# A change to a kernel

A Trainium2 kernel in raw Bass. Each change is traced through the code before it is run; then its result is given, and at the end why.

## The inputs

From the reference program:

~~~python
D_MODEL = 1024
BATCH = 1
SEQ = 256
DEPTH = 1
DEC_BATCH = 8
DEC_SEQ = 8
PAST_LEN = 2048
PAGE_SIZE = 128
CHUNK = 128
A_GROUPS = 8
A_GROUP_DIM = D_MODEL // 8
A_WIDTH = A_GROUPS * A_GROUP_DIM
POOL_WINDOWS = (2, 4, 8, 16)
POOL_GROUPS = len(POOL_WINDOWS)
POOL_GROUP_DIM = D_MODEL // 8
POOL_WIDTH = POOL_GROUPS * POOL_GROUP_DIM
POOL_HIST = max(POOL_WINDOWS) - 1
MEM_LEN = 256
MEM_HEADS = 4
MEM_HEAD_DIM = D_MODEL // 8
MEM_WIDTH = MEM_HEADS * MEM_HEAD_DIM
N_BRANCHES = 3
OFF_P = 2 * A_WIDTH
OFF_Q = OFF_P + POOL_WIDTH
OFF_G = OFF_Q + MEM_WIDTH
C_IN = OFF_G + N_BRANCHES * D_MODEL
N_EXPERTS = 32
TOP_K = 4
D_FF = D_MODEL
SWIGLU_LIMIT = 7.0
SWIGLU_ALPHA = 1.702
EXPERT_BLOCK = 128
LN_EPS = 1e-5
DN_ALPHA = (2 * DEPTH) ** 0.25
DN_BETA = (8 * DEPTH) ** -0.25
kernel_name = 'gated_hybrid_chunkmlp_pool_memattn_moe'
~~~

The reference program's inputs, by name, type and shape:

~~~text
x_prompt: float32 [1, 256, 1024]
x_sample: float32 [8, 8, 1024]
state_pool: float32 [1, 8, 15, 512]
cache_mem_k: float32 [1, 8, 256, 4, 128]
cache_mem_v: float32 [1, 8, 256, 4, 128]
mem_prompt: float32 [1, 256, 1024]
w_in: float32 [1, 1024, 6144]
b_in: float32 [1, 6144]
ln_v_g: float32 [1, 1024]
ln_v_b: float32 [1, 1024]
w_s: float32 [1, 8, 128, 128]
b_s: float32 [1, 8, 128]
w_a_out: float32 [1, 1024, 1024]
w_pool: float32 [1, 4, 128, 128]
ls_pool: float32 [1, 512]
w_b_out: float32 [1, 512, 1024]
w_mk: float32 [1, 1024, 512]
w_mv: float32 [1, 1024, 512]
w_m_out: float32 [1, 512, 1024]
w_o: float32 [1, 1024, 1024]
ln1_g: float32 [1, 1024]
ln1_b: float32 [1, 1024]
w_r: float32 [1, 1024, 32]
b_r: float32 [1, 32]
w1: float32 [1, 32, 1024, 2048]
b1: float32 [1, 32, 2048]
w2: float32 [1, 32, 1024, 1024]
b2: float32 [1, 32, 1024]
ln2_g: float32 [1, 1024]
ln2_b: float32 [1, 1024]
~~~

## The kernel

This version passes the check below. Parts that the changes do not touch are left out, as marked.

~~~python
from contextlib import ExitStack
import concourse.bass as bass
from concourse import mybir
F32 = mybir.dt.float32
F32R = mybir.dt.float32r
BF16 = mybir.dt.bfloat16
I32 = mybir.dt.int32
ALU = mybir.AluOpType
ACT = mybir.ActivationFunctionType
AX = mybir.AxisListType
P = 128
D = 1024
KD = D // P
HALF = D // 2
SEQ, NB, LS = 256, 8, 8
T = SEQ + NB * LS
ROWS = [128, 128, 64]
# ... lines 18 to 21 left out
NE, TOPK = 32, 4
CAP = 64
PASSES = T // CAP
SCALE = float(P) ** -0.5
# ... lines 26 to 69 left out
TILES = {key: n for n, key in enumerate(head_tiles())}
# ... lines 71 to 79 left out
def build(nc, a, o):
    ctx = ExitStack()
    with ctx:
        def sem(name):
            return ctx.enter_context(nc.semaphore(name))
# ... lines 85 to 90 left out
        def at(name, shape, off, dt=F32):
            return nc.alloc_sbuf_tensor_at(name, shape, dt, offset=off)
# ... lines 93 to 123 left out
        x_lo = at("x_lo", [P, 3, D], rC, F32R)
        rD = region(10240)
        xT_hi = at("xT_hi", [P, KD, T], rD, F32R)
# ... lines 127 to 133 stand in the diff
        mkT = at("mkT", [P, HEADS, MEM], rE + 8192)
        kTs = at("kTs", [P, NB, 2, MEM], rE)
        QSTEP = NB * LS + LS
# ... lines 137 to 139 left out
        b2x = at("b2x", [3 * NE, D], rE + 8192)
        x_hi = at("x_hi", [P, 3, D], rE, F32R)
# ... lines 142 to 165 left out
        xg = at("xg", [P, KD, 2, CAP], rJ)
# ... lines 167 to 179 left out
        ident = small("ident", [P, P])
# ... lines 181 to 187 left out
        selcol = small("selcol", [3 * NE, NE + 2])
        sel = small("sel", [3 * NE, 2, CAP], BF16)
# ... lines 190 to 198 left out
        gb1 = small("gb1", [P, 2, KD])
# ... lines 200 to 226 left out
        ps = ctx.enter_context(nc.psum_tensor("ps", [P, 8, 512], F32))
        slot_full = [sem(f"slot_full{i}") for i in range(HR)]
        big_full = [sem(f"big_full{i}") for i in range(BIGS)]
        spare_full = sem("spare_full")
        slot_free = sem("slot_free")
        bank_full = [sem(f"bank_full{i}") for i in range(8)]
        bank_free = [sem(f"bank_free{i}") for i in range(8)]
        x_in = [sem(f"x_in{tt}") for tt in range(3)]
        bias_in, vparam_in, const_in, ws_in, hist_in, ln_in, b1_in, b2_in = (sem(n) for n in (
            "bias_in", "vparam_in", "const_in", "ws_in", "hist_in", "ln_in", "b1_in", "b2_in"))
        cv_out, mkv_out, pout_out, hist_out, y_out = (sem(n) for n in (
            "cv_out", "mkv_out", "pout_out", "hist_out", "y_out"))
        consts, ops_pool, ops_dve = sem("consts"), sem("ops_pool"), sem("ops_dve")
        first_low = sem("first_low")
        w_high, w_low, x_high, mem_high, a_high, a_low, o_high, yb_high, h_high = (sem(n) for n in (
            "w_high", "w_low", "x_high", "mem_high", "a_high", "a_low", "o_high", "yb_high", "h_high"))
        gb1_in, ones_ready, wr_ready, quad_sum_ready = (sem(n) for n in ("gb1_in", "ones_ready", "wr_ready", "quad_sum_ready"))
        v_norm, wsT_ready, a_ready = (sem(n) for n in ("v_norm", "wsT_ready", "a_ready"))
        var_ready, std_ready, rstd_ready = sem("var_ready"), sem("std_ready"), sem("rstd_ready")
        sm_max, sm_done, qmask_ready, d_ready, h_added = (sem(n) for n in (
            "sm_max", "sm_done", "qmask_ready", "d_ready", "h_added"))
        norm2_ready = sem("norm2_ready")
        x1_left, x1_right, y_left, y_right, right_normal = (sem(n) for n in (
            "x1_left", "x1_right", "y_left", "y_right", "right_normal"))
        lg_ready, ge_ready, mask_ready, ebias_ready, npass_ready = (sem(n) for n in (
# ... lines 252 to 259 stand in the diff
            "sg_ready", "act_ready", "act_turned", "actT_ready"))
        last_done, last_added = sem("last_done"), sem("last_added")
        y_done, y_left_out, y_right_out, part_done, part_added = (sem(n) for n in (
            "y_done", "y_left_out", "y_right_out", "part_done", "part_added"))
        def bank(*key):
            return ps[:, TILES[key] % 8, :]
# ... lines 266 to 271 left out
        def copied(*key):
            return bank_free[TILES[key] % 8], TILES[key] // 8 + 1
# ... lines 274 to 295 left out
        BIAS = {k: v // P for k, v in OFF.items()}
        LS_COL = 48
# ... lines 298 to 308 left out
            return wcols(a[w], 256 * i)
        block = ctx.enter_context(nc.Block())
        def gate_used(n):
# ... lines 312 to 317 stand in the diff
        def norm_half(link, buf, tt, side, g, b):
            r, c = slice(0, ROWS[tt]), slice(HALF * side, HALF * side + HALF)
            v = buf[r, tt, c]
            link(nc.vector.scalar_tensor_tensor(out=v, in0=v, scalar=mv[r, tt, 0:1], in1=g[r, c],
# ... lines 322 to 327 stand in the diff
                 bank("x1T", tt, h)[:, 0:4 * m].rearrange("p (k t) -> p k t", k=4)).then_inc(*frees("x1T", tt, h))
        @block.sync
        def _(sp):
# ... lines 331 to 378 left out
            sp.wait_ge(ebias_ready, 1)
# ... lines 380 to 396 left out
            passes = sp.value_load(npass[0:1, 0:1], min_val=1, max_val=PASSES)
# ... lines 398 to 404 left out
            for h in range(2):
                sp.dma_start(o["y_s"][:, HALF * h:HALF * h + HALF], y2[64 * h:64 * h + 64, :]).then_inc(y_out, 16)
# ... lines 407 to 409 left out
            for h in range(2):
                sp.wait_ge(y_left, 3 + h)
                sp.dma_start(o["y_p"][P:2 * P, HALF * h:HALF * h + HALF],
                             yacc[:, 1, HALF * h:HALF * h + HALF]).then_inc(y_out, 16)
            sp.wait_ge(y_out, 80)
        @block.gpsimd
        def _(pool):
# ... lines 417 to 425 left out
            select(ident[:, :], ALU.not_equal, 1.0, 0, [[-1, P]], 1).then_inc(consts, 1)
# ... lines 427 to 442 left out
            pool.iota(slotj_i[:, :], [[1, CAP]], base=1, channel_multiplier=0).then_inc(consts, 1)
# ... lines 444 to 464 left out
            pool.tensor_tensor(channels(ring_lo[:, 0, :], 1), channels(ring[:, 0, :], 1),
                               channels(w_hi[:, 0, :], 1).bitcast(F32), ALU.subtract).then_inc(w_low, 1)
            lows(*SPLITS[at_v + 1:at_mk])
            pool.wait_ge(*copied("ws", 0))
            pool.wait_ge(*copied("ws", 1))
# ... lines 470 to 477 left out
            for m in range(2):
                pool.wait_ge(*copied("mv", m))
            pool.dma_start(o["mv"].rearrange("(m p) c -> p m c", m=2), mvp[:, :, :]).then_inc(mkv_out, 16)
            for m in range(2):
                pool.wait_ge(*copied("mkp", m))
            pool.dma_start(o["mk"].rearrange("(m p) c -> p m c", m=2), mkp[:, :, :]).then_inc(mkv_out, 16)
            lows(*SPLITS[at_gate:at_gate + 2])
            pool.wait_ge(*copied("pout", 0))
# ... lines 486 to 503 left out
            def right_half(nth, buf, tt, g, b):
                r, c = slice(0, ROWS[tt]), slice(HALF, D)
                pool.wait_ge(right_normal, nth)
                link(pool.tensor_tensor(buf[r, tt, c], buf[r, tt, c], g[r, c], ALU.mult))
                return pool.tensor_tensor(buf[r, tt, c], buf[r, tt, c], b[r, c], ALU.add)
            pool.wait_ge(*full(*last_use("wo", 3)))
            for tt in (2, 0):
                r = slice(0, ROWS[tt])
# ... lines 512 to 519 stand in the diff
            pool.wait_ge(pout_out, 32)
            pool.wait_ge(hist_out, 16)
        @block.scalar
        def _(act):
# ... lines 524 to 527 left out
            def high(*key):
# ... lines 529 to 532 left out
                act.copy(w_hi[:, i % 2, :], slot(*key)).then_inc(w_high, 1)
            def high_after(*key):
                high(*SPLITS[SPLITS.index(key) + 2])
            for k in range(KD):
                act.wait_ge(*full("xT", k))
                act.copy(xT_hi[:, k, :], bank("xT", k)[:, 0:T]).then_inc(x_high, 1)
# ... lines 539 to 544 left out
            def normal_right(nth, buf, tt, done):
                r = slice(0, ROWS[tt])
                act.wait_ge(rstd_ready, nth)
                act.activation(buf[r, tt, HALF:D], buf[r, tt, HALF:D], ACT.Identity, bias=shift[r, tt:tt + 1],
                               scale=rstd[r, tt:tt + 1]).then_inc(done, 1)
            act.wait_ge(*copied("bias", 0))
            for c in range(KD):
                act.wait_ge(*full("v", c))
                act.activation(vT[:, c, :], bank("v", c)[:, 0:T], ACT.Gelu_apprx_tanh,
                               bias=bT[:, BIAS["v"] + c:BIAS["v"] + c + 1]).then_inc(*frees("v", c))
                if c % 2:
                    high_after("v", c // 2)
            for c in range(KD):
                act.wait_ge(*full("u", c))
                act.activation(uT[:, c, :], bank("u", c)[:, 0:T], ACT.Gelu_apprx_tanh,
                               bias=bT[:, BIAS["u"] + c:BIAS["u"] + c + 1]).then_inc(*frees("u", c))
# ... lines 561 to 574 left out
            for g in range(GA):
                act.wait_ge(a_ready, g + 1)
                act.copy(aT_hi[:, g, :], uT[:, g, :]).then_inc(a_high, 1)
# ... lines 578 to 580 left out
            for i in range(2):
                act.wait_ge(*full("mkp", i))
                act.copy(mkp[:, i, :], bank("mkp", i)).then_inc(*frees("mkp", i))
            for h in range(HEADS):
                act.wait_ge(*full("q", h))
                act.activation(qT[:, h, :], bank("q", h)[:, 0:T], ACT.Identity,
                               bias=bT[:, BIAS["q"] + h:BIAS["q"] + h + 1]).then_inc(*frees("q", h))
                if h % 2:
                    high_after("q", h // 2)
            for g in range(PG):
                act.wait_ge(*full("p", g))
                act.activation(pcur[:, g, :], bank("p", g)[:, 0:T], ACT.Identity,
                               bias=bT[:, BIAS["p"] + g:BIAS["p"] + g + 1]).then_inc(*frees("p", g))
            for h in range(HEADS):
                act.wait_ge(sm_max, h + 1)
                for lt in range(2):
                    j = 2 * h + lt
                    ins = act.activation(Pp[:, h, lt, :], bank("sc", h)[:, lt * MEM:(lt + 1) * MEM], ACT.Exp,
                                         bias=nmx[:, j:j + 1], scale=SCALE, accum_out=ssum[:, j:j + 1])
                ins.then_inc(*frees("sc", h))
            for hp in range(2):
# ... lines 602 to 606 left out
                act.activation(Ps[:, hp, :], bank("ss", hp)[:, 0:MEM], ACT.Exp, bias=nmx[:, 8 + hp:9 + hp],
                               scale=SCALE, accum_out=ssum[:, 8 + hp:9 + hp]).then_inc(*frees("ss", hp))
            for kind, h in (("pt", 0), ("pt", 1), ("o", 0), ("pt", 2), ("o", 1), ("pt", 3), ("o", 2), ("o", 3)):
# ... lines 610 to 613 left out
                else:
                    act.copy(oT_hi[:, h, 0:SEQ], bank("o", h)[:, 0:SEQ]).then_inc(o_high, 1)
            act.wait_ge(*full("sv", 0))
            act.copy(sov[:, 0, :], bank("sv", 0)).then_inc(*frees("sv", 0))
            for i in range(2):
                high_after("p", i)
            def gate(kind, c, n):
# ... lines 621 to 623 left out
                act.activation(gbuf[:, n % 4, :], bank(kind, c)[:, 0:T], ACT.Sigmoid,
                               bias=bT[:, BIAS[kind] + c:BIAS[kind] + c + 1]).then_inc(*frees(kind, c))
# ... lines 626 to 630 left out
            for g in range(PG):
                act.wait_ge(*full("yb", g))
                act.activation(ybT_hi[:, g, :], bank("yb", g)[:, 0:T], ACT.Copy,
                               scale=bT[:, LS_COL + g:LS_COL + g + 1]).then_inc(yb_high, 1)
            for gk, wk, first in (("gB", "wb", KD), ("gM", "wm", 2 * KD)):
                for i in range(2):
# ... lines 637 to 642 left out
                    if wk == "wm":
                        for c in range(4 * i, 4 * i + 4):
                            act.wait_ge(h_added, KD + c + 1)
                            act.copy(hT_hi[:, c, :], bank("wm", c)[:, 0:T]).then_inc(h_high, 1)
                    if (wk, i) != ("wm", 0):
                        high_after(wk, i)
            for i in range(2):
                high_after("wo", i)
            def halve(tt):
# ... lines 652 to 658 stand in the diff
            root(5, 0)
            normal_right(5, x, 0, x1_right)
            halve(0)
            root(6, 1)
            normal_right(6, x, 1, x1_right)
            for tt, h in ((2, 0), (2, 1), (1, 1)):
# ... lines 665 to 699 stand in the diff
                    r = slice(64 * h, 64 * h + 64)
                    act.copy(to[r, :], ln2[r, i, HALF * h:HALF * h + HALF]).then_inc(norm2_ready, 1)
            pair(0, 0)
            with act.Fori(1, PAIRS) as i:
                pair(0, i)
            act.wait_ge(npass_ready, 1)
# ... lines 706 to 713 stand in the diff
                        pair(q, i)
            root(7, 2)
            root(8, 0)
            act.wait_ge(rstd_ready, 7)
            act.activation(yacc[:, 0, HALF:D], yacc[:, 0, HALF:D], ACT.Identity, bias=shift[:, 0:1],
                           scale=rstd[:, 0:1]).then_inc(right_normal, 1)
            root(9, 1)
        @block.vector
        def _(dve):
# ... lines 723 to 727 left out
            def moments(tt, parts, nth):
                r = slice(0, ROWS[tt])
                link(dve.bn_aggr(mv[r, tt, :], stats[r, tt, 0:parts, :].rearrange("p c s -> p (c s)")))
                dve.tensor_scalar(rstd[r, tt:tt + 1], mv[r, tt, 1:2], EPS, None, ALU.add).then_inc(var_ready, 1)
# ... lines 732 to 735 left out
            def inverse(tt, nth):
# ... lines 737 to 739 left out
                dve.tensor_scalar(shift[r, tt:tt + 1], mv[r, tt, 0:1], rstd[r, tt:tt + 1], -1.0,
                                  ALU.mult, ALU.mult).then_inc(rstd_ready, 1)
# ... lines 742 to 753 left out
            dve.tensor_tensor(channels(ring_lo[:, 0, :], 0), channels(ring[:, 0, :], 0),
                              channels(w_hi[:, 0, :], 0).bitcast(F32), ALU.subtract).then_inc(first_low, 1)
            dve.wait_ge(*full("bias", 0))
            dve.tensor_copy(bT[:, :], bank("bias", 0)[:, 0:52]).then_inc(*frees("bias", 0))
# ... lines 758 to 778 left out
            for nth, tt in enumerate(TILE_ORDER):
                r = slice(0, ROWS[tt])
                for h in range(2):
                    dve.wait_ge(*copied("vt", tt, h))
# ... lines 783 to 793 left out
            for i in range(4):
                dve.wait_ge(mem_high, i + 1)
                two = slice(2 * i, 2 * i + 2)
                dve.tensor_tensor(memT_lo[:, two, :], bank("mem", i).rearrange("p (k m) -> p k m", k=2),
                                  memT_hi[:, two, :].bitcast(F32), ALU.subtract).then_inc(*frees("mem", i))
            dve.wait_ge(*full("bd", 0))
            dve.tensor_tensor(bd[:, :, :], bank("bd", 0)[0:64, :].rearrange("p (g t) -> p g t", g=GA),
                              bdmask[:, :, :].rearrange("p b t -> p (b t)").unsqueeze(1)
                              .broadcast_to([NB * LS, GA, NB * LS]), ALU.mult).then_inc(*frees("bd", 0))
# ... lines 803 to 807 left out
            for g in range(GA):
# ... lines 809 to 819 left out
                dve.wait_ge(*copied("mix", g))
                dve.wait_ge(*copied("u", g))
                dve.tensor_tensor(uT[:, g, :], uT[:, g, :], tmp, ALU.mult).then_inc(a_ready, 1)
# ... lines 823 to 908 left out
            for g in range(PG):
                dve.wait_ge(*copied("p", g))
# ... lines 911 to 933 left out
            for c in range(KD):
                dve.wait_ge(*full("wa", c))
                dve.wait_ge(*copied("gA", c))
# ... lines 937 to 960 left out
            for g, w in (("gB", "wb"), ("gM", "wm")):
# ... lines 962 to 964 left out
                for c in range(KD):
                    dve.wait_ge(*full(w, c))
                    dve.wait_ge(*copied(g, c))
                    if g == "gB":
                        dve.tensor_tensor(gbuf[:, c % 4, :], bank(w, c)[:, 0:T], gbuf[:, c % 4, :], ALU.mult)\
                           .then_inc(*frees(w, c))
                        dve.wait_ge(*copied(w, c))
                        dve.tensor_tensor(hT[:, c, :], hT[:, c, :], gbuf[:, c % 4, :], ALU.add).then_inc(h_added, 1)
# ... lines 973 to 975 left out
                    dve.tensor_tensor(h, h, hT[:, c, :], ALU.add).then_inc(h_added, 1)
# ... lines 977 to 981 left out
            dve.tensor_tensor(brb[:, :], bank("rb", 0)[:, 0:NE], brb[:, :], ALU.add).then_inc(*frees("rb", 0))
            for s, tt in TOKEN_ORDER:
# ... lines 984 to 990 left out
                if (s, tt) == (0, 0):
                    dve.wait_ge(b1_in, 48)
                    three_parts(b1s, b1x).then_inc(ebias_ready, 1)
                dve.wait_ge(*copied("wo", s, tt))
# ... lines 995 to 1009 left out
            dve.wait_ge(*copied("rb", 0))
            for tt in TILE_ORDER:
                r = slice(0, ROWS[tt])
                dve.wait_ge(*full("rt", tt))
                dve.tensor_tensor(lg[r, tt, :], bank("rt", tt)[r, 0:NE], brb[r, :], ALU.add).then_inc(*frees("rt", tt))
                dve.wait_ge(*copied("rt", tt))
# ... lines 1016 to 1021 left out
            for tt in range(3):
                ins = dve.tensor_tensor_scan(ceq[:, tt, :], eq[:, tt, :], zeros32[:, :], nsel[:, tt:tt + 1],
                                             ALU.add, ALU.add)
            link(ins)
            link(dve.scalar_tensor_tensor(out=eq[:, :, :], in0=ceq[:, :, :], scalar=float(TOPK), in1=eq[:, :, :],
                                          op0=ALU.is_le, op1=ALU.mult))
# ... lines 1028 to 1035 stand in the diff
            rk = bank("rank", 0)[:, 0:4 * NE].rearrange("p (t e) -> p t e", t=4)
            dve.wait_ge(*full("rank", 0))
            dve.scalar_tensor_tensor(out=slotv[:, 0:2, 0:NE], in0=rk[:, 0:2, :], scalar=1.0, in1=mask[:, 0:2, :],
                                     op0=ALU.add, op1=ALU.mult)
            dve.scalar_tensor_tensor(out=slotv[0:64, 2, 0:NE], in0=rk[0:64, 2, :], scalar=1.0,
                                     in1=mask[0:64, 2, :], op0=ALU.add, op1=ALU.mult)
            dve.tensor_reduce(cmax[:, 0:1], rk[0:1, 3, :], AX.X, ALU.max).then_inc(*frees("rank", 0))
            dve.wait_ge(*copied("rank", 0))
            def picks(i):
                two = bass.ds(2 * i, 2)
                dve.tensor_tensor(pick[:, 0:2, :, :],
                                  slotj[:, :].unsqueeze(1).unsqueeze(1).broadcast_to([P, 2, 2, CAP]),
                                  slotv[:, 0:2, two].unsqueeze(3).broadcast_to([P, 2, 2, CAP]), ALU.is_equal)
# ... lines 1049 to 1057 stand in the diff
                dve.tensor_copy(ypair[row:row + CAP, HALF:D], ps[CAP:2 * CAP, YB, :]).then_inc(y_right_out, 1)
            def total(t):
                return y2 if t == 4 else yacc[:, t // 2, HALF * (t % 2):HALF * (t % 2) + HALF]
            def add_part(m, t):
                dve.wait_ge(part_done, 5 * m + t + 1)
# ... lines 1063 to 1069 stand in the diff
                        r = slice(0, ROWS[tt])
                        ins = dve.tensor_scalar(pickg[r, tt, par, :], slotj[r, :],
                                                slotv[r, tt, bass.ds(2 * i + par, 1)],
                                                gates[r, tt, bass.ds(2 * i + par, 1)], ALU.is_equal, ALU.mult)
                ins.then_inc(pickg_ready, 1)
                if first:
                    dve.wait_ge(x_split, 2)
                    dve.wait_ge(last_split, 2)
# ... lines 1078 to 1087 left out
                for par in range(2):
                    e = 2 * n + par
                    dve.wait_ge(up_done, e + 1)
                    dve.tensor_scalar(gm[:, :], ps[:, GB, :], SW_LIMIT, None, ALU.min).then_inc(gm_ready, 1)
# ... lines 1092 to 1095 left out
                    dve.scalar_tensor_tensor(out=act_s[:, :], in0=lin[:, :], scalar=1.0, in1=sg[:, :],
                                             op0=ALU.add, op1=ALU.mult).then_inc(act_ready, 1)
                    choose(2 * i + par + 2, par)
                    if par == 0:
                        if not first:
                            add_part(n - 1, 4)
                        right_output(e, 0)
                dve.wait_ge(pickT_turned, n + 1)
                dve.tensor_copy(pickT[:, :], ps[:, ST, 0:T]).then_inc(pickT_ready, 1)
# ... lines 1105 to 1118 stand in the diff
            link(dve.tensor_reduce(gsum[:, :], ge[:, :, :], AX.X, ALU.add))
            link(dve.reciprocal(gsum[:, :], gsum[:, :]))
            link(dve.tensor_tensor(gates[:, :, 0:NE], ge[:, :, :], gsum[:, :].unsqueeze(2).broadcast_to([P, 3, NE]),
                                   ALU.mult))
            pair(0, 0, first=True)
            with dve.Fori(1, PAIRS) as i:
                pair(0, i)
# ... lines 1126 to 1132 stand in the diff
                    dve.wait_ge(slots_moved, q)
                    picks(0)
                    with dve.Fori(0, PAIRS) as i:
                        pair(q, i)
            def last_add(t):
                nth = LAST_PARTS.index(t) + 1
                dve.wait_ge(last_done, nth)
                dve.tensor_tensor(total(t), ps[:, LAST_BANKS[t], :], total(t), ALU.add).then_inc(last_added, 1)
# ... lines 1141 to 1162 left out
            dve.scalar_tensor_tensor(out=y2, in0=y2, scalar=rstd[:, 2:3], in1=b2ln[:, :],
                                     op0=ALU.mult, op1=ALU.add).then_inc(y_left, 1)
# ... lines 1165 to 1170 left out
        def _(pe):
            def opens(*key):
                if TILES[key] >= 8:
                    pe.wait_ge(bank_free[TILES[key] % 8], TILES[key] // 8)
                return bank(*key)
            def contract(out, pairs):
                last = len(pairs) - 1
                for k, (lhsT, rhs) in enumerate(pairs):
                    ins = pe.matmul(out, lhsT, rhs, start=(k == 0), stop=(k == last))
                return ins
            def to_channels(kind, c, rhs, nk=KD):
# ... lines 1182 to 1186 left out
                for step, (w, x_part) in enumerate(((hi, 0), (hi, 1), (lo, 0))):
# ... lines 1188 to 1191 left out
                    for k in range(nk):
                        if (kind, c) == ("v", 0) and step < 2:
                            pe.wait_ge(*((x_high, k + 1), copied("xT", k))[step])
# ... lines 1195 to 1197 left out
            def to_tokens(kind, srcT, high):
# ... lines 1199 to 1202 left out
                for s, tt in TOKEN_ORDER:
# ... lines 1204 to 1206 left out
                    for j, sj in enumerate(ss):
# ... lines 1208 to 1211 left out
                        for n, (step, k) in enumerate(order):
                            if k == 0:
                                pe.wait_ge(w_high if step < 2 else w_low, SPLITS.index((kind, sj)) + 1)
                            if (s, tt) == (0, 0):
                                pe.wait_ge(*(copied("wm", k) if step == 1 else (high, k + 1)))
# ... lines 1217 to 1230 left out
            pe.transpose(opens("bias", 0)[:, 0:52], brow[:, :], ident[0:52, 0:52]).then_inc(*fills("bias", 0))
# ... lines 1232 to 1234 left out
            for tt in TILE_ORDER:
                for h in range(2):
                    out, m = opens("vt", tt, h), ROWS[tt]
                    for k in range(4):
                        pe.wait_ge(*copied("v", 4 * h + k))
# ... lines 1240 to 1332 left out
            for kind, h in (("pt", 0), ("pt", 1), ("o", 0), ("pt", 2), ("o", 1), ("pt", 3), ("o", 2), ("o", 3)):
# ... lines 1334 to 1341 left out
                else:
                    pe.wait_ge(*copied("pt", h))
                    for m in range(2):
                        pe.wait_ge(*copied("mv", m))
# ... lines 1346 to 1353 left out
            for hp in range(2):
                pe.wait_ge(*copied("pst", hp))
# ... lines 1356 to 1370 left out
            for i in range(2):
                pe.wait_ge(*copied("sv", i))
# ... lines 1373 to 1376 left out
            for g in range(PG):
                pe.wait_ge(*copied("p", g))
# ... lines 1379 to 1392 left out
            for gk, wk, rhs in (("gB", "wb", ybT), ("gM", "wm", oT)):
                for i in range(2):
                    for c in range(4 * i, 4 * i + 4):
                        to_channels(gk, c, xT)
                    for key in (("yb", c) for c in range(PG)) if wk == "wb" else (
                            ("o", 0), ("o", 1), ("o", 2), ("o", 3), ("so", 0), ("so", 1)):
                        pe.wait_ge(*copied(*key))
# ... lines 1400 to 1406 left out
            def keep_clock(out, n):
                for _ in range(n):
                    pe.matmul(out[:, 0:P], ident[:, :], ident[:, :], start=True, stop=True)
            for tt in TILE_ORDER:
                m, nth = ROWS[tt], TILE_ORDER.index(tt) + 1
                for h in range(2):
                    out = opens("x1T", tt, h)
                    pe.wait_ge((x1_left, x1_right)[h], nth)
                    for k in range(4):
                        c = HALF * h + 2 * P * (k // 2)
                        every_other = x[0:m, tt, c:c + 2 * P].rearrange("s (p k) -> s k p", k=2)[:, k % 2, :]
                        ins = pe.transpose(out[:, m * k:m * k + m], every_other, ident[0:m, 0:m])
                    ins.then_inc(*fills("x1T", tt, h))
            for part, tiles in enumerate(((2, 0), (1,))):
                cols = QUAD_COLS[part]
                out = opens("quad", part)
                for tt in tiles:
                    for h in range(2):
                        pe.wait_ge(*copied("x1T", tt, h))
# ... lines 1426 to 1429 left out
                ins.then_inc(*fills("quad", part))
            pe.wait_ge(quad_sum_ready, 1)
            for tt in TILE_ORDER:
                out = opens("rt", tt)
                pe.wait_ge(*copied("quad", 1 if tt == 1 else 0))
# ... lines 1435 to 1437 left out
            keep_clock(out, 6)
            pe.wait_ge(mask_ready, 1)
            for tt in range(4):
                m = ROWS[tt] if tt < 3 else P
                pairs = [(ones[0:ROWS[j], 0:m], mask[0:ROWS[j], j, :]) for j in range(tt)]
                if tt < 3:
# ... lines 1444 to 1465 stand in the diff
                    pe.matmul(ps[CAP * hh:CAP * hh + CAP, b, :], sel[:, par, :], b1s[:, 512 * p:512 * p + 512],
                              start=True, stop=False)
            def part(out, t):
                tt, dh = t // 2, t % 2
                if tt < 2:
                    return pe.matmul(out, pickT[:, P * tt:P * tt + P], ypair[:, HALF * dh:HALF * dh + HALF],
# ... lines 1472 to 1476 left out
            def combine_part(m, t):
# ... lines 1478 to 1483 left out
                part(ps[:, O0 + t % 2, :], t).then_inc(part_done, 1)
            def pair(q, i, first=False):
                n = q * PAIRS + i
# ... lines 1487 to 1499 stand in the diff
                            for dh in range(2):
                                pe.matmul(ps[CAP * dh:CAP * dh + CAP, YB, :], sel[:, par, :],
                                          b2s[:, 512 * dh:512 * dh + 512], start=True, stop=False)
                        if kk == 0:
                            pe.wait_ge(big_full[w1_big], 16 * (e + 1))
                        for p, (b, hh) in enumerate(UP_PARTS):
                            ins = pe.matmul(ps[CAP * hh:CAP * hh + CAP, b, :], xg[:, k, par, :],
                                            big[:, w1_big, SLOT * kk + 512 * p:SLOT * kk + 512 * p + 512],
                                            start=False, stop=(k == KD - 1))
                        if kk == 1:
# ... lines 1510 to 1522 stand in the diff
                        ins = pe.transpose(ps[:, AT, P * c:P * c + P], every_fourth, ident[:, :])
                    ins.then_inc(act_turned, 1)
                    if par == 1:
                        pe.wait_ge(pickg_ready, n + 1)
                        if not first:
# ... lines 1528 to 1535 left out
                    for j in range(2):
# ... lines 1537 to 1545 left out
                        w = w.rearrange("p (k n) -> p k n", k=4)
                        for kk in range(4):
                            for dh in range(2):
                                ins = pe.matmul(ps[CAP * dh:CAP * dh + CAP, YB, :], actT[:, kk, j, :],
# ... lines 1550 to 1565 stand in the diff
            pe.wait_ge(npass_ready, 1)
# ... lines 1567 to 1577 stand in the diff
            pe.wait_ge(y_left_out, passes * NE)
# ... lines 1579 to 1585 stand in the diff
        'ln1_b', 'w_r', 'b_r', 'w1', 'b1', 'w2', 'b2', 'ln2_g', 'ln2_b']
_OUTS = [('y_p', (SEQ, D), (1, SEQ, D)), ('y_s', (NB * LS, D), (NB, LS, D)),
         ('pool_p', (HIST, 512), (1, 1, HIST, 512)), ('pool_s', (NB, HIST, 512), (1, NB, HIST, 512)),
         ('mk', (MEM, 512), (1, 1, MEM, HEADS, P)), ('mv', (MEM, 512), (1, 1, MEM, HEADS, P)),
         ('cv', (NB * LS, D), (1, NB, LS, D))]
# ... lines 1591 to 1596 left out
    arrays, ins, outs = {}, {}, {}
# ... lines 1598 to 1601 left out
        ins[name] = nc.dram_tensor(f"in_{name}", v.shape, _mybir.dt.from_np(v.dtype), kind="ExternalInput").ap()
# ... lines 1603 to 1607 left out
~~~

## The check

Each version is built for the chip and then run in the instruction-level simulator with its race detector on. The run must end, and the outputs must be finite and agree with the reference within bounds. A version can fail by a data race, a semaphore race, a deadlock, NaN or inf, wrong values, a read of memory that it has not written, or a refusal by the build. The simulator fills memory that was never written with NaN and refuses most reads of bytes that still belong to an earlier tile. The race detector takes semaphore waits and drains, with what follows from them, as order. Queue order serves between TensorE's matmuls and transposes, except in the row-tile case below; on another engine it does not order a compute instruction's write after an earlier compute instruction's read, whatever the distance. It also counts as data races, when nothing orders them, two engines on one PSUM bank and 32-partition quadrant, reads included; two matmuls from different row tiles of one tiling mode into one bank and quadrant; and two Pool instructions in which different Q7 cores both read or both write the same 16 partitions, the cores being counted from each operand's start partition. A wait on an engine's compute instruction covers its earlier compute instructions. Most reads of SBUF or PSUM bytes last written under another tensor's name are refused, padding included.

## Change 1, to the kernel above

~~~diff
--- before.py
+++ after.py
@@ -127,7 +127,6 @@
         x1T = at("x1T", [P, KD, T], rD)
         pick = at("pick", [P, 3, 2, CAP], rD, F32R)
         pickg = at("pickg", [P, 3, 2, CAP], rD + 1536)
-        xrow = at("xrow", [P, D], rD + 3072)
         rE = region(23040)
         bvb = at("bvb", [P, 2, D], rE)
         memT_hi = at("memT_hi", [P, KD, MEM], rE + 12288, F32R)
@@ -252,8 +251,8 @@
             "lg_ready", "ge_ready", "mask_ready", "ebias_ready", "npass_ready"))
         slots_moved, pick_ready, sel_ready, pickg_ready, pickT_turned, pickT_ready = (sem(n) for n in (
             "slots_moved", "pick_ready", "sel_ready", "pickg_ready", "pickT_turned", "pickT_ready"))
-        x_halved, x_split, last_split, rows_done, rows_copied = (sem(n) for n in (
-            "x_halved", "x_split", "last_split", "rows_done", "rows_copied"))
+        x_halved, x_split, last_split, xg_first = (sem(n) for n in (
+            "x_halved", "x_split", "last_split", "xg_first"))
         xg_done, xg_ready, up_done, gm_ready, lin_ready = (sem(n) for n in (
             "xg_done", "xg_ready", "up_done", "gm_ready", "lin_ready"))
         sg_ready, act_ready, act_turned, actT_ready = (sem(n) for n in (
@@ -312,6 +311,7 @@
             return copied("wa", n) if n < KD else (h_added, n - KD + 1)
         GB, LB, XG, AT, YB, O0, ST = 0, 1, 2, 4, 5, 6, 7
         PAIRS = NE // 2
+        FIRST_BANKS = (XG, AT, O0, ST)
         LAST_PARTS = (4, 0, 1, 2, 3)
         LAST_BANKS = (AT, ST, YB, XG, O0)
         UP_PARTS = [(GB, 0), (GB, 1), (LB, 0), (LB, 1)]
@@ -322,6 +322,10 @@
                                                 op0=ALU.subtract, op1=ALU.mult))
             return nc.vector.scalar_tensor_tensor(out=v, in0=v, scalar=rstd[r, tt:tt + 1], in1=b[r, c],
                                                   op0=ALU.mult, op1=ALU.add)
+        def by_pair(v):
+            return v.rearrange("s (j p k) -> s j k p", p=P, k=2)
+        def by_chunk(v):
+            return v.rearrange("s (j k p) -> s j k p", p=P, k=2)
         def turned(copy, tt, h):
             m = ROWS[tt]
             copy(x1T[:, 4 * h:4 * h + 4, ROUTER_COL[tt]:ROUTER_COL[tt] + m],
@@ -512,8 +516,8 @@
                 pool.wait_ge(x_halved, TILE_ORDER.index(tt) + 1)
                 if tt == 0:
                     pool.wait_ge(x1_left, 3)
-                pool.tensor_tensor(x_lo[r, tt, :], x[r, tt, :], x_hi[r, tt, :].bitcast(F32), ALU.subtract)\
-                    .then_inc(x_split, 1)
+                pool.tensor_tensor(by_chunk(x_lo[r, tt, :]), by_pair(x[r, tt, :]),
+                                   by_chunk(x_hi[r, tt, :]).bitcast(F32), ALU.subtract).then_inc(x_split, 1)
             right_half(1, yacc, 0, ln2[:, 0, :], ln2[:, 1, :]).then_inc(y_right, 1)
             pool.wait_ge(cv_out, 16)
             pool.wait_ge(mkv_out, 32)
@@ -652,7 +656,7 @@
                 r = slice(0, ROWS[tt])
                 act.wait_ge(x1_left, TILE_ORDER.index(tt) + 1)
                 act.wait_ge(x1_right, TILE_ORDER.index(tt) + 1)
-                act.copy(x_hi[r, tt, :], x[r, tt, :]).then_inc(x_halved, 1)
+                act.copy(by_chunk(x_hi[r, tt, :]), by_pair(x[r, tt, :])).then_inc(x_halved, 1)
             root(4, 2)
             normal_right(4, x, 2, x1_right)
             halve(2)
@@ -665,35 +669,33 @@
                 act.wait_ge(*full("x1T", tt, h))
                 turned(act.copy, tt, h)
             halve(1)
-            def rows_gathered(g, h):
-                act.wait_ge(rows_done, 2 * g + h + 1)
-                act.copy(xrow[:, HALF * h:HALF * h + HALF], ps[:, XG + h, :]).then_inc(rows_copied, 1)
+            def spread(k, chunk):
+                return act.activation(xg[:, k, :, :].rearrange("p e c -> p (e c)"), chunk, ACT.Identity,
+                                      bias=gb1[:, 1, k:k + 1], scale=gb1[:, 0, k:k + 1])
             def gathered(g, h):
-                act.wait_ge(xg_done, 2 * g + h + 1)
+                act.wait_ge(xg_done, 2 * g + h + 4)
                 for k in range(4 * h, 4 * h + 4):
-                    ins = act.activation(xg[:, k, :, :].rearrange("p e c -> p (e c)"),
-                                         ps[:, XG + h, P * (k % 4):P * (k % 4) + P], ACT.Identity,
-                                         bias=gb1[:, 1, k:k + 1], scale=gb1[:, 0, k:k + 1])
+                    ins = spread(k, ps[:, XG + h, P * (k % 4):P * (k % 4) + P])
                 ins.then_inc(xg_ready, 1)
             def pair(q, i):
                 for par in range(2):
                     e = (q * NE + 2 * i) + par
                     act.wait_ge(gm_ready, e + 1)
                     act.activation(sg[:, :], gm[:, :], ACT.Silu, scale=SW_ALPHA).then_inc(sg_ready, 1)
-                    rows_gathered(q * (PAIRS + 1) + i + 1, par)
                     act.wait_ge(act_turned, e + 1)
                     act.activation(actT[:, :, :, :], ps[:, AT, :].rearrange("p (c h s) -> p c h s", c=4, h=2),
                                    ACT.Copy, scale=1.0 / SW_ALPHA).then_inc(actT_ready, 1)
                     if par == 1:
-                        gathered(q * (PAIRS + 1) + i + 1, 0)
+                        for h in range(2):
+                            gathered(q * (PAIRS + 1) + i + 1, h)
                     act.wait_ge(y_done, e + 1)
                     act.copy(ypair[CAP * par:CAP * par + CAP, 0:512], ps[0:CAP, YB, :]).then_inc(y_left_out, 1)
-                gathered(q * (PAIRS + 1) + i + 1, 1)
-            for h in range(2):
-                rows_gathered(0, h)
-                gathered(0, h)
+            for k in (1, 3):
+                act.wait_ge(xg_done, k + 1)
+                spread(k, ps[:, FIRST_BANKS[k], 0:P]).then_inc(xg_ready, 1)
             act.wait_ge(lg_ready, 1)
             act.activation(ge[:, :, :], ge[:, :, :], ACT.Exp).then_inc(ge_ready, 1)
+            gathered(0, 1)
             act.wait_ge(ln_in, 64)
             for i, to in enumerate((g2s, b2ln)):
                 for h in range(2):
@@ -706,8 +708,6 @@
             passes = act.value_load(npass[0:1, 0:1], min_val=1, max_val=PASSES)
             with act.If(passes > 1):
                 with act.Fori(1, passes) as q:
-                    for h in range(2):
-                        rows_gathered(q * (PAIRS + 1), h)
                     for h in range(2):
                         gathered(q * (PAIRS + 1), h)
                     with act.Fori(0, PAIRS) as i:
@@ -1028,8 +1028,13 @@
             dve.tensor_tensor(mask[:, :, :], gt[:, :, :], eq[:, :, :], ALU.add).then_inc(mask_ready, 1)
             def last_lower(h):
                 c = slice(HALF * h, HALF * h + HALF)
-                dve.tensor_tensor(x_lo[:, 1, c], x[:, 1, c], x_hi[:, 1, c].bitcast(F32), ALU.subtract)\
-                   .then_inc(last_split, 1)
+                dve.tensor_tensor(by_chunk(x_lo[:, 1, c]), by_pair(x[:, 1, c]), by_chunk(x_hi[:, 1, c]).bitcast(F32),
+                                  ALU.subtract).then_inc(last_split, 1)
+            def choose(e, par):
+                dve.tensor_copy(sel[:, par, :], selcol[:, bass.ds(e, 1)].broadcast_to([3 * NE, CAP]))\
+                   .then_inc(sel_ready, 1)
+            for par in range(2):
+                choose(par, par)
             dve.wait_ge(x_halved, 3)
             last_lower(0)
             dve.wait_ge(mask_ready, 1)
@@ -1049,9 +1054,6 @@
                 dve.tensor_tensor(pick[0:64, 2, :, :], slotj[0:64, :].unsqueeze(1).broadcast_to([64, 2, CAP]),
                                   slotv[0:64, 2, two].unsqueeze(2).broadcast_to([64, 2, CAP]), ALU.is_equal)\
                    .then_inc(pick_ready, 1)
-            def choose(e, par):
-                dve.tensor_copy(sel[:, par, :], selcol[:, bass.ds(e, 1)].broadcast_to([3 * NE, CAP]))\
-                   .then_inc(sel_ready, 1)
             def right_output(e, par):
                 row = CAP * par
                 dve.wait_ge(y_done, e + 1)
@@ -1063,7 +1065,7 @@
                 dve.tensor_tensor(total(t), ps[:, O0 + t % 2, :], total(t), ALU.add).then_inc(part_added, 1)
             def pair(q, i, first=False):
                 n = q * PAIRS + i
-                dve.wait_ge(rows_done, 2 * (q * (PAIRS + 1) + i + 1))
+                dve.wait_ge(xg_done, 2 * (q * (PAIRS + 1) + i + 1) + 3)
                 picks(i + 1)
                 for par in range(2):
                     for tt in range(3):
@@ -1105,14 +1107,16 @@
                 right_output(2 * n + 1, 1)
             dve.wait_ge(pout_out, 32)
             picks(0)
-            for par in range(2):
-                choose(par, par)
             last_lower(1)
             dve.tensor_tensor(ge[:, :, :], lg[:, :, :], top8[:, :, 0:1].broadcast_to([P, 3, NE]), ALU.subtract)\
                .then_inc(lg_ready, 1)
             link(dve.tensor_scalar(late[:, :], thr[:, :], cmax[:, 0:1], None, ALU.is_lt))
             link(dve.tensor_reduce(cmax[:, 1:2], late[:, :], AX.X, ALU.add))
             dve.tensor_scalar(npass[:, :], cmax[:, 1:2], 1.0, None, ALU.add).then_inc(npass_ready, 1)
+            for k in (0, 2):
+                dve.wait_ge(xg_done, k + 1)
+                dve.tensor_scalar(xg[:, k, :, :].rearrange("p e c -> p (e c)"), ps[:, FIRST_BANKS[k], 0:P],
+                                  gb1[:, 0, k:k + 1], gb1[:, 1, k:k + 1], ALU.mult, ALU.add).then_inc(xg_first, 1)
             dve.wait_ge(npass_ready, 1)
             dve.wait_ge(ge_ready, 1)
             link(dve.tensor_tensor(ge[:, :, :], ge[:, :, :], mask[:, :, :], ALU.mult))
@@ -1126,7 +1130,7 @@
             passes = dve.value_load(npass[0:1, 0:1], min_val=1, max_val=PASSES)
             with dve.If(passes > 1):
                 with dve.Fori(1, passes) as q:
-                    dve.wait_ge(rows_done, q * (2 * PAIRS + 2))
+                    dve.wait_ge(xg_done, q * (2 * PAIRS + 2) + 3)
                     dve.tensor_scalar(slotv[:, 0:2, 0:NE], slotv[:, 0:2, 0:NE], -float(CAP), None, ALU.add)
                     dve.tensor_scalar(slotv[0:64, 2, 0:NE], slotv[0:64, 2, 0:NE], -float(CAP), None, ALU.add)\
                        .then_inc(slots_moved, 1)
@@ -1444,22 +1448,17 @@
                     pairs.append((upper[0:m, 0:m], mask[0:m, tt, :]))
                 ins = contract(out[0:m, NE * tt:NE * tt + NE], pairs)
             ins.then_inc(*fills("rank", 0))
-            for key, n in TILES.items():
-                if n >= len(TILES) - 8:
-                    pe.wait_ge(*copied(*key))
-            def gather_rows(g, h):
+            def gather_chunk(k, out):
+                return contract(out, [(part[0:ROWS[tt], tt, P * k:P * k + P],
+                                       pick[0:ROWS[tt], tt, :, :].rearrange("p e s -> p (e s)"))
+                                      for tt in range(3) for part in (x_hi, x_lo)])
+            def gather_half(h):
+                for k in range(4 * h, 4 * h + 4):
+                    ins = gather_chunk(k, ps[:, XG + h, P * (k % 4):P * (k % 4) + P])
+                return ins
+            def gather(g, h):
                 pe.wait_ge(pick_ready, g + 1)
-                contract(ps[:, XG + h, :],
-                         [(pick[0:ROWS[tt], tt, :, :].rearrange("p e s -> p (e s)"),
-                           part[0:ROWS[tt], tt, HALF * h:HALF * h + HALF])
-                          for tt in range(3) for part in (x_hi, x_lo)]).then_inc(rows_done, 1)
-            def gather_turn(g, h):
-                pe.wait_ge(rows_copied, 2 * g + h + 1)
-                for k in range(4):
-                    c = HALF * h + 2 * P * (k // 2)
-                    every_other = xrow[:, c:c + 2 * P].rearrange("s (p k) -> s k p", k=2)[:, k % 2, :]
-                    ins = pe.transpose(ps[:, XG + h, P * k:P * k + P], every_other, ident[:, :])
-                ins.then_inc(xg_done, 1)
+                gather_half(h).then_inc(xg_done, 1)
             def up_bias(n, par):
                 pe.wait_ge(sel_ready, 2 * n + par + 1)
                 for p, (b, hh) in enumerate(UP_PARTS):
@@ -1487,13 +1486,14 @@
                 g = q * (PAIRS + 1) + i
                 for par in range(2):
                     e = 2 * n + par
-                    if par == 0:
-                        pe.wait_ge(xg_ready, 2 * g + 1)
+                    if par == 0 and not first:
+                        pe.wait_ge(xg_ready, 2 * g + 3)
                     for k in range(KD):
+                        if par == 0 and first and k < 5:
+                            pe.wait_ge(*((xg_first, 1), (xg_ready, 1), (xg_first, 2), (xg_ready, 2),
+                                         (xg_ready, 3))[k])
                         w1_big, kk = EXPERT_BIGS[k // 2], k % 2
                         if k == KD // 2:
-                            if par == 0:
-                                pe.wait_ge(xg_ready, 2 * g + 2)
                             if par == 1:
                                 pe.wait_ge(y_left_out, e)
                                 pe.wait_ge(y_right_out, e)
@@ -1510,13 +1510,12 @@
                             ins.then_inc(slot_free if k < KD - 1 else up_done, 1)
                         if par == 0 and not first and 1 <= k <= 4:
                             combine_part(n - 1, k - 1)
-                        if par == 0 and first and k == 0:
-                            gather_turn(0, 1)
-                    gather_rows(g + 1, par)
+                        if par == 0 and first and k == 1:
+                            pe.wait_ge(last_split, 2)
+                            gather_half(1).then_inc(xg_done, 1)
+                    gather(g + 1, par)
                     if par == 0 and not first:
                         combine_part(n - 1, 4)
-                    if par == 1:
-                        gather_turn(g + 1, 0)
                     pe.wait_ge(act_ready, e + 1)
                     for c in range(4):
                         every_fourth = act_s[:, :].rearrange("s (p k) -> s k p", k=4)[:, c, :]
@@ -1550,16 +1549,18 @@
                                                 w[:, kk, 512 * dh:512 * dh + 512], start=False,
                                                 stop=(j == 1 and kk == 3))
                         ins.then_inc(slot_free if j == 0 else y_done, 1)
-                gather_turn(g + 1, 1)
-            keep_clock(ps[:, XG, :], 2)
+            last_eight = {n % 8: key for key, n in TILES.items() if n >= len(TILES) - 8}
+            for b in (GB, LB):
+                pe.wait_ge(*copied(*last_eight[b]))
+            pe.wait_ge(ebias_ready, 1)
+            up_bias(0, 0)
+            for b in range(LB + 1, 8):
+                pe.wait_ge(*copied(*last_eight[b]))
             pe.wait_ge(x_split, 2)
             pe.wait_ge(last_split, 1)
-            gather_rows(0, 0)
-            pe.wait_ge(ebias_ready, 1)
-            up_bias(0, 0)
-            gather_turn(0, 0)
-            pe.wait_ge(last_split, 2)
-            gather_rows(0, 1)
+            pe.wait_ge(pick_ready, 1)
+            for k, b in enumerate(FIRST_BANKS):
+                gather_chunk(k, ps[:, b, 0:P]).then_inc(xg_done, 1)
             pair(0, 0, first=True)
             with pe.Fori(1, PAIRS) as i:
                 pair(0, i)
@@ -1567,11 +1568,9 @@
             passes = pe.value_load(npass[0:1, 0:1], min_val=1, max_val=PASSES)
             with pe.If(passes > 1):
                 with pe.Fori(1, passes) as q:
-                    pe.wait_ge(xg_ready, q * (2 * PAIRS + 2))
+                    pe.wait_ge(xg_ready, q * (2 * PAIRS + 2) + 1)
                     for h in range(2):
-                        gather_rows(q * (PAIRS + 1), h)
-                    for h in range(2):
-                        gather_turn(q * (PAIRS + 1), h)
+                        gather(q * (PAIRS + 1), h)
                     with pe.Fori(0, PAIRS) as i:
                         pair(q, i)
             pe.wait_ge(pickT_ready, passes * PAIRS)
@@ -1579,7 +1578,7 @@
             pe.wait_ge(y_right_out, passes * NE)
             for t in LAST_PARTS:
                 if LAST_BANKS[t] == XG:
-                    pe.wait_ge(xg_ready, passes * (2 * PAIRS + 2))
+                    pe.wait_ge(xg_ready, passes * (2 * PAIRS + 2) + 1)
                 part(ps[:, LAST_BANKS[t], :], t).then_inc(last_done, 1)
 _INS = ['x_prompt', 'x_sample', 'state_pool', 'cache_mem_k', 'cache_mem_v', 'mem_prompt', 'w_in', 'b_in', 'ln_v_g',
         'ln_v_b', 'w_s', 'b_s', 'w_a_out', 'w_pool', 'ls_pool', 'w_b_out', 'w_mk', 'w_mv', 'w_m_out', 'w_o', 'ln1_g',
~~~

### Trace

1. Hunks in order.
- `xrow` goes from region rD. The semaphores `rows_done` and `rows_copied` go and `xg_first` comes.
- `FIRST_BANKS = (2, 4, 6, 7)` is added, with the views `by_pair` and `by_chunk`.
- Pool `x_lo`, ACT `x_hi` and DVE `last_lower` now write permuted channels.
- ACT: `spread` handles first chunks 1 and 3, `gathered` waits at `2*g+h+4`, and both halves run in par 1.
- DVE: `choose` for both parities moves up, chunks 0 and 2 are written into `xg`, and the pick waits use `xg_done`.
- PE: chunks are gathered directly with x as lhsT and `pick` as rhs. The transposes go, `up_bias(0, 0)` moves ahead of the gathers, and the waits are renumbered.

2. Channel order. The old transpose gave chunk k, partition p the channel `256*(k//2) + 2p + k%2`. `by_pair` on 1024 columns has j=4, with element (j,k,p) at 256j+2p+k. `by_chunk` puts that element at 256j+128k+p, which is chunk 2j+k. The channel is the same. `last_lower` on a half has j=2 and base 512h, so it lands in the same chunks. The gather lhsT is [rows, 128 channels] and the rhs is [rows, 128 slots], so the output is [128 channels, 128 slots]. The columns run (e s), as `xg`'s (e c) does.

3. Operand legality. The permuted views have three free dims (4, 2, 128), as many as the [P, 2, 2, CAP] patterns in `picks`. The innermost step is 2 elements in SBUF, element aligned. Both matmul operands are F32R. The output is 128 fp32 columns, within one bank. The DVE `tensor_scalar` reads one PSUM tensor and two fp32 [P,1] scalars, and writes SBUF; this is legal. It computes x*gb1[:,0,k]+gb1[:,1,k], the same affine as ACT.

4. `xg_done` counts. First chunks: 1 to 4. `gather_half(1)`: 5. gather(1,0): 6, gather(1,1): 7, so (g,h) gives 2g+h+4. ACT `gathered(0,1)` waits 5 and `gathered(1,0)` waits 6, which match. DVE pair at g waits 2(g+1)+3: g=0 gives 5, g=16 gives 37, and gather(16,1) is 37. For q=1 the wait is 34+3=37, which is gather(16,1). All correct.

5. `xg_ready` counts. Chunk 1: 1, chunk 3: 2, `gathered(0,1)`: 3, `gathered(1,*)`: 4 and 5. PE pair at g=1 waits 2+3=5. The q=1 start waits 34+1=35, and `gathered(16,1)` is 2*16+3=35. The final wait is passes*34+1, the same form. Each of the three semaphores has a single incrementing engine, so no wait can be met by rival increments.

6. First-trip banks. Does anything still own banks 2, 4, 6 or 7? `last_eight` holds eight consecutive n, hence every residue. PE waits for banks 0 and 1 before `up_bias`, and for 2 through 7 before the chunks. Chunk start flags clear only banks 2, 4, 6 and 7, and `gather_half(1)` clears bank 3. As the Trainium skill says of PSUM, the clear covers the bank and quadrants written, so the open bias groups in banks 0 and 1 survive. In `gather_half` the four groups are closed one after another, so bit clearing harms none of them.

7. Readers against later PE writes. DVE reads banks 2 and 6, ACT reads 4 and 7. PE at k=0..4 waits `xg_first` 1, `xg_ready` 1, `xg_first` 2, `xg_ready` 2, `xg_ready` 3. All five pass before `gather(1, 0)` writes bank 2, before the transposes write bank 4, and before any write of 6 or 7. Bank 3 is written at k=1 and read by ACT under `xg_done` 5. Its next write is in par 1, after `xg_ready` 3. In later pairs `xg_ready >= 2g+3` stands ahead of both gathers. No bank conflict remains.

8. Overwriting `xg` earlier in a pair. `gathered(g+1, 0)` and `(g+1, 1)` run after the wait on `act_turned` for par 1, which PE raises after par 1's up matmuls, the last readers of `xg`. DVE's first chunks reach PE through `xg_first` and come back to ACT through `act_turned`, so the rewrite is ordered. The first DVE write of `xg` waits `xg_done` 1. That follows all eight copied banks, `x_split` 2, `last_split` and `pick_ready` 1, as ACT's first write did before. Earlier tenants of rJ are in left-out lines.

9. x splits. Chunks 0..3 read columns 0:512. Tile 1 is covered by `last_split` 1, which DVE raises after `x_halved` 3. Tiles 2 and 0 are covered by `x_split` 2. Half 1 waits `last_split` 2 at k==1. `pick` is overwritten only after `xg_done` 5, which follows every gather of g=0. The next gather waits `pick_ready` 2.

10. Deadlock question. DVE runs `choose`, `last_lower(0)`, rank, `picks(0)`, `last_lower(1)`, `lg_ready`, and only then waits `xg_done` 1 and 3. PE needs `sel_ready` 1, `last_split` 1 and `pick_ready` 1, all raised earlier. ACT handles chunks 1 and 3, then needs `lg_ready`, already raised ahead of DVE's chunk work. It then exps, and only after that waits `xg_done` 5. PE reaches 5 with `xg_first` 1, `xg_ready` 1 and `last_split` 2. DVE's `ge_ready` wait needs only ACT's exp, which needs no later DVE work. In par 1 ACT waits for `gather(g+1,1)`, which PE issues before its act transposes, so no circle forms.

11. Moved or new reads. `choose` now runs before the waits on `x_halved`, rank and `pout_out`. `selcol`'s writer and DVE's constants wait are in left-out lines. It sits after the whole router chain, far from the early constants. `sel` is first read under `sel_ready`. DVE's first-chunk `tensor_scalar` newly reads `gb1`; its load wait is also unprinted. ACT read `gb1` before, so some wait exists, and DVE's `xg_done` wait comes late. These two cannot be settled from the printed lines, and nothing printed contradicts them.

12. Removed waits. `rows_copied` guarded only `xrow` and the reuse of banks 2 and 3, and that reuse is now guarded as in step 7. `pick` keeps its offset in rD, and its aliases with `x1T` are still behind full rank and `pout_out`. Helper definitions precede their uses.

13. Weighing. The counts, banks and channel permutation all close. The riskiest new access is DVE's first-chunk write of `xg` with its read of `gb1`. `dve.wait_ge(xg_done, k + 1)` orders the write after PE's chunk, and `xg_first` orders the consumers. The residue is the hidden producers of `gb1`, `selcol` and the rJ tenants. A pass is forecast.

Verdict before the run: it passes the check (chance of passing: 84 in 100).

### Result

The version passed the check. It also gave the right result on a Trainium2 chip.

## Why change 1 passed

A near version failed with a data race:

~~~text
PsumBankConflict: PSUM bank conflict (core 0): DVE READ(ps) and the earlier PE WRITE(ps) both use PSUM bank 2, partitions 0-31, and nothing orders them: the earlier instruction is PE instruction #2375 and engine DVE is only synchronized with PE instructions through #2365.
Prior Instruction I-5501 :  PE Matmult out=[dt.float32@ps_set+1408:[[4096, 128], [1, 128]]] in=[dt.float32r@pick_74_set+128:[[384, 128], [1, 128]], dt.float32r@x_lo_71_set+1408:[[3072, 128], [1, 128]]] start_tensor_calc=False stop_tensor_calc=False tile_size=(128, 128) tile_position=(0, 0) 
[cut]
~~~

From that version to this one (the hunks that bear on the fault; 5 others are left out):

~~~diff
--- before.py
+++ after.py
@@ -312,4 +312,5 @@
         GB, LB, XG, AT, YB, O0, ST = 0, 1, 2, 4, 5, 6, 7
         PAIRS = NE // 2
+        FIRST_BANKS = (XG, AT, O0, ST)
         LAST_PARTS = (4, 0, 1, 2, 3)
         LAST_BANKS = (AT, ST, YB, XG, O0)
@@ -691,7 +691,7 @@
                     act.wait_ge(y_done, e + 1)
                     act.copy(ypair[CAP * par:CAP * par + CAP, 0:512], ps[0:CAP, YB, :]).then_inc(y_left_out, 1)
-            for j in range(2):
-                act.wait_ge(xg_done, j + 1)
-                spread(2 * j + 1).then_inc(xg_ready, 1)
+            for k in (1, 3):
+                act.wait_ge(xg_done, k + 1)
+                spread(k, ps[:, FIRST_BANKS[k], 0:P]).then_inc(xg_ready, 1)
             act.wait_ge(lg_ready, 1)
             act.activation(ge[:, :, :], ge[:, :, :], ACT.Exp).then_inc(ge_ready, 1)
@@ -1114,9 +1114,8 @@
             link(dve.tensor_reduce(cmax[:, 1:2], late[:, :], AX.X, ALU.add))
             dve.tensor_scalar(npass[:, :], cmax[:, 1:2], 1.0, None, ALU.add).then_inc(npass_ready, 1)
-            for j in range(2):
-                dve.wait_ge(xg_done, j + 1)
-                dve.tensor_scalar(xg[:, 2 * j, :, :].rearrange("p e c -> p (e c)"),
-                                  ps[:, XG, 2 * P * j:2 * P * j + P], gb1[:, 0, 2 * j:2 * j + 1],
-                                  gb1[:, 1, 2 * j:2 * j + 1], ALU.mult, ALU.add).then_inc(xg_first, 1)
+            for k in (0, 2):
+                dve.wait_ge(xg_done, k + 1)
+                dve.tensor_scalar(xg[:, k, :, :].rearrange("p e c -> p (e c)"), ps[:, FIRST_BANKS[k], 0:P],
+                                  gb1[:, 0, k:k + 1], gb1[:, 1, k:k + 1], ALU.mult, ALU.add).then_inc(xg_first, 1)
             dve.wait_ge(npass_ready, 1)
             dve.wait_ge(ge_ready, 1)
@@ -1560,6 +1560,6 @@
             pe.wait_ge(last_split, 1)
             pe.wait_ge(pick_ready, 1)
-            gather_chunks(0, 0, 2).then_inc(xg_done, 1)
-            gather_chunks(0, 2, 4).then_inc(xg_done, 1)
+            for k, b in enumerate(FIRST_BANKS):
+                gather_chunk(k, ps[:, b, 0:P]).then_inc(xg_done, 1)
             pair(0, 0, first=True)
             with pe.Fori(1, PAIRS) as i:
~~~

The delicate place is the first trip, where DVE and ACT drain chunks while PE is still producing the next ones. `gather_chunk(k, ps[:, b, 0:P]).then_inc(xg_done, 1)` with `FIRST_BANKS = (XG, AT, O0, ST)` puts chunks 0 to 3 in banks 2, 4, 6 and 7, with one increment each. When DVE passes `xg_done` 1 it reads bank 2, while PE writes only 4, 6 and 7; its next matmuls, into banks 0 and 1, wait for `xg_first` 1, which that read raises. `gather_half(1)` goes to bank 3, so it is clear of bank 6 even if DVE is still reading there. Bank 2 is written again by `gather(g + 1, par)`, after the k < 5 waits on `xg_first` and `xg_ready`.

The near version put all four chunks in bank 2 and incremented after each two. Its message names a matmul at `ps_set+1408`: 1408 = 2·512 + 3·128, so bank 2, chunk 3. `x_lo` at 1408 = 1024 + 384 is tile 1, chunk 3. PE #2375 is the fourth of chunk 3's six matmuls if #2365 ends chunk 1 (2365 + 6 + 4), which fits `xg_done` 1. DVE's read is likely chunk 0's. Disjoint columns do not help: the check's rule, and the Trainium skill's PSUM page, count bank and quadrant. That page reports such collisions as a hardware error; no chip run of the near version is shown.

The trace in hindsight. Steps 6 and 7 decided it: they list who owns, reads and rewrites each bank. One detail of step 4 is false: no pair has g=16. The pairs of the first pass end at g=15, which waits 35 (`gather(15, 1)`), and those of q=1 begin at g=17; DVE's wait for 37 is only the one at the start of q=1. The forecast does not depend on it. Step 7 tested only rewrites of a bank already drained; it left implicit that the remaining first chunks go to other banks during a read, which is the hazard the near run hit. Step 13 named DVE's write of `xg` and read of `gb1` as the riskiest, so the bank spread was not singled out. Step 8 (tenants of rJ) and step 11 (`selcol`, `gb1`) rested on left-out lines; the pass shows no fault there in the simulated run. The recounts hold: `xg_done` 5, 6, 7 and 37, `xg_ready` 3, 5 and 35.

To carry over. When a change lets a reader start on a partly finished set of PSUM outputs, check which bank and quadrant the producer writes next under that count: separate columns of one bank are not enough.
